# A change to a kernel

A Trainium2 kernel in Tile for eight cores. Each change is traced through the code before it is run; then its result is given, and at the end why.

## The inputs

From the reference program:

~~~python
D_MODEL = 2048
BATCH = 1
SEQ = 256
DEPTH = 1
SSM_EXPAND = 2
SSM_D_INNER = SSM_EXPAND * D_MODEL
SSM_HEAD_DIM = 64
SSM_HEADS = SSM_D_INNER // SSM_HEAD_DIM
SSM_GROUPS = 8
SSM_HEADS_PER_GROUP = SSM_HEADS // SSM_GROUPS
SSM_STATE = 128
SSM_CONV = 4
SSM_CHUNK = 256
SSM_CONV_CH = SSM_D_INNER + 2 * SSM_GROUPS * SSM_STATE
ATT_HEAD_DIM = 64
ATT_HEADS = D_MODEL // (2 * ATT_HEAD_DIM)
ATT_QK = 2 * ATT_HEADS * ATT_HEAD_DIM
ATT_V = ATT_HEADS * 2 * ATT_HEAD_DIM
Q_BLOCK = 128
ROPE_THETA = 10000.0
FFN_HIDDEN = (((8 * D_MODEL + 2) // 3 + 255) // 256) * 256
IN_SIZES = (SSM_D_INNER, SSM_CONV_CH, SSM_HEADS, ATT_QK, ATT_QK, ATT_V, D_MODEL, D_MODEL)
IN_TOTAL = sum(IN_SIZES)
NORM_EPS = 1e-6
SUBLN_EPS = 1e-5
kernel_name = "hybrid_gated_ssd_diffattn_swiglu"
_drawn_inputs = setup_float32
def setup_float32(seed: int = 0) -> dict:
    key = jax.random.key(0)
    ks = jax.random.split(key, 24)
    f32 = jnp.float32
    L = DEPTH
    def normal(k, shape, scale):
        return jax.random.normal(k, shape, f32) * scale
    dt0 = jnp.exp(jax.random.uniform(ks[5], (L, SSM_HEADS), f32, math.log(1e-3), math.log(1e-1)))
    return {
        'x': normal(ks[0], (BATCH, SEQ, D_MODEL), 1.0),
        'mix_norm_w': 1.0 + normal(ks[1], (L, D_MODEL), 0.02),
        'w_in': normal(ks[2], (L, D_MODEL, IN_TOTAL), D_MODEL ** -0.5),
        'conv_w': normal(ks[3], (L, SSM_CONV, SSM_CONV_CH), SSM_CONV ** -0.5),
        'conv_b': normal(ks[4], (L, SSM_CONV_CH), 0.02),
        'dt_bias': dt0 + jnp.log(-jnp.expm1(-dt0)),
        'a_log': jnp.log(jax.random.uniform(ks[6], (L, SSM_HEADS), f32, 1.0, 16.0)),
        'd_skip': 1.0 + normal(ks[7], (L, SSM_HEADS), 0.02),
        'ssm_norm_w': 1.0 + normal(ks[8], (L, SSM_D_INNER), 0.02),
        'w_ssm_proj': normal(ks[9], (L, SSM_D_INNER, D_MODEL), SSM_D_INNER ** -0.5),
        'q_norm_w': 1.0 + normal(ks[10], (L, ATT_HEAD_DIM), 0.02),
        'k_norm_w': 1.0 + normal(ks[11], (L, ATT_HEAD_DIM), 0.02),
        'lambda_q1': normal(ks[12], (L, ATT_HEAD_DIM), 0.1),
        'lambda_k1': normal(ks[13], (L, ATT_HEAD_DIM), 0.1),
        'lambda_q2': normal(ks[14], (L, ATT_HEAD_DIM), 0.1),
        'lambda_k2': normal(ks[15], (L, ATT_HEAD_DIM), 0.1),
        'subln_w': 1.0 + normal(ks[16], (L, 2 * ATT_HEAD_DIM), 0.02),
        'w_attn_proj': normal(ks[17], (L, ATT_V, D_MODEL), ATT_V ** -0.5),
        'w_out': normal(ks[18], (L, D_MODEL, D_MODEL), D_MODEL ** -0.5),
        'ffn_norm_w': 1.0 + normal(ks[19], (L, D_MODEL), 0.02),
        'w_ffn_gate': normal(ks[20], (L, D_MODEL, FFN_HIDDEN), D_MODEL ** -0.5),
        'w_ffn_up': normal(ks[21], (L, D_MODEL, FFN_HIDDEN), D_MODEL ** -0.5),
        'w_ffn_down': normal(ks[22], (L, FFN_HIDDEN, D_MODEL), FFN_HIDDEN ** -0.5),
    }
def setup_float32(seed=0):
    import zlib
    import numpy as np
    out = dict(_drawn_inputs(seed))
    spreads = {}
    factors = {'conv_b': 4.219,
     'd_skip': 8.0,
     'ssm_norm_w': 5.824,
     'q_norm_w': 6.723,
     'k_norm_w': 7.165,
     'lambda_q2': 8.0,
     'subln_w': 7.018,
     'ffn_norm_w': 4.587}
    for name, (base, spread) in spreads.items():
        noise = np.random.default_rng([zlib.crc32(name.encode()), seed]).standard_normal(out[name].shape)
        drawn = base * np.exp(spread * noise) if base else spread * noise
        out[name] = __import__('jax').numpy.asarray(drawn.astype(out[name].dtype))
    for name, factor in factors.items():
        out[name] = (out[name] * factor).astype(out[name].dtype)
    return out
def setup_inputs():
    return {k: jnp.asarray(v).astype(jnp.bfloat16) for k, v in setup_float32(0).items()}
~~~

## The kernel

This version passes the check below. Parts that the changes do not touch are left out, as marked.

~~~python
import numpy as np
from concourse import mybir, bass
from concourse.masks import make_identity
BF = mybir.dt.bfloat16
F32 = mybir.dt.float32
F16 = mybir.dt.float16
AF = mybir.ActivationFunctionType
OP = mybir.AluOpType
AX = mybir.AxisListType
CORES = ("core_a", "core_b", "hbm")
GROUPS = [list(range(8))]
O_Z, O_XS, O_B, O_C, O_DT, O_Q, O_K, O_V, O_GS, O_GA = 0, 4096, 8192, 9216, 10240, 10304, 12352, 14400, 16448, 18496
# ... lines 13 to 26 left out
class Loader:
# ... lines 28 to 31 left out
    def grant(self, n, inst=None):
        self.credit += [inst] * n
        self.pump()
    def pump(self):
        while self.credit and len(self.tiles) < len(self.jobs):
# ... lines 37 to 40 left out
            shape, issue = self.jobs[j]
            t = self.pool.tile([128, 2112], BF, tag="w", name=f"w{j}")
            v = t[:, 0:shape[0] * shape[1]].rearrange("p (a b) -> p a b", b=shape[1])
# ... lines 44 to 46 left out
            self.tiles.append(v)
# ... lines 48 to 54 left out
def body(tc, nc, ins, outs):
    out = outs[0][0]
    rope = nc.inline_tensor(rope_table(), name="rope_tab")
    with tc.sbuf_pool(name="const", bufs=1) as cp, tc.sbuf_pool(name="wts", bufs=RING) as wp, \
            tc.sbuf_pool(name="act", bufs=1) as ap, tc.sbuf_pool(name="tmp", bufs=2) as tp, \
            tc.psum_pool(name="pacc", bufs=3) as pacc, tc.psum_pool(name="ptp", bufs=2) as ptp, \
            tc.psum_pool(name="psm", bufs=3) as psm:
        def acc(shape, name, dt=F32):
            return pacc.tile(shape, dt, tag="acc", name=name)
        def sm(shape, name, dt=F32):
            return psm.tile(shape, dt, tag="sm", name=name)
        def tps(shape, name, dt=BF):
            return ptp.tile(shape, dt, tag="tp", name=name)
        cst = cp.tile([8, 768], BF, name="cst")
        wz = cp.tile([128, 256], BF, name="wz")
        nc.vector.memset(wz[:], 0.0)
# ... lines 71 to 80 stand in the diff
        nc.scalar.dma_start(out=mixr[:], in_=ins["mix_norm_w"][0].rearrange("(r n) -> r n", n=128))
        identf = cp.tile([128, 128], F32, name="identf")
# ... lines 83 to 85 left out
        rstat = cp.tile([128, 2, 4], F32, name="rstat")
        nc.gpsimd.memset(rstat[:], 0.0)
        nhalf = cp.tile([128, 8], F32, name="nhalf")
        nc.gpsimd.memset(nhalf[:], -0.5)
# ... lines 90 to 107 left out
        nc.gpsimd.tensor_tensor(out=selb[:], in0=identf[0:24, 0:8], in1=identf[0:24, 8:16], op=OP.add)
        nc.gpsimd.tensor_tensor(out=selb[:], in0=selb[:], in1=identf[0:24, 16:24], op=OP.add)
        cmask = cp.tile([128, 384], BF, name="cmask")
        nc.gpsimd.tensor_scalar(out=cmask[:, 0:128], in0=upf[:], scalar1=0.25, scalar2=None, op0=OP.mult)
        nc.gpsimd.memset(cmask[:, 128:256], 0.25)
        nc.gpsimd.tensor_copy(out=cmask[:, 256:384], in_=cmask[:, 0:128])
# ... lines 114 to 119 stand in the diff
            names[name] = list(range(len(jobs), len(jobs) + len(js)))
            jobs.extend(js)
        def win(off, kh):
            return ((8, 256), lambda t: [nc.sync.dma_start(out=t, in_=w_in[:, 8 * kh:8 * kh + 8, bass.ds(pid * 256 + off, 256)])])
        def winq(kh):
            def issue(t):
                return [nc.sync.dma_start(out=t[:, :, 0:256], in_=w_in[:, 8 * kh:8 * kh + 8, bass.ds(pid * 256 + O_Q, 256)]),
                        nc.sync.dma_start(out=t[:, :, 256:264], in_=w_in[:, 8 * kh:8 * kh + 8, bass.ds(pid * 8 + O_DT, 8)])]
            return ((8, 264), issue)
        def win512(off, j, kh):
            return ((8, 256), lambda t: [nc.sync.dma_start(out=t, in_=w_in[:, 8 * kh:8 * kh + 8, bass.ds(pid * 512 + (off + 256 * j), 256)])])
        def winbc(kh):
            def issue(t):
                return [nc.sync.dma_start(out=t[:, :, 128 * i:128 * i + 128], in_=w_in[:, 8 * kh:8 * kh + 8, bass.ds(pid * 128 + o, 128)])
                        for i, o in enumerate((O_B, O_C))]
            return ((8, 256), issue)
        def plain(src, k0, c0=0):
            return ((8, 256), lambda t: [nc.sync.dma_start(out=t, in_=src[:, k0:k0 + 8, c0:c0 + 256])])
        add("q", [winq(kh) for kh in range(2)])
        add("k", [win(O_K, kh) for kh in range(2)])
        add("xs0", [win512(O_XS, 0, kh) for kh in range(2)])
        add("xs1", [win512(O_XS, 1, kh) for kh in range(2)])
        add("bc", [winbc(kh) for kh in range(2)])
        add("z0", [win512(O_Z, 0, kh) for kh in range(2)])
# ... lines 144 to 156 stand in the diff
            add(f"g{g}", [plain(wg, 8 * kh, 256 * g) for kh in range(2)])
            add(f"u{g}", [plain(wu, 8 * kh, 256 * g) for kh in range(2)])
        def gu2(kq):
            def issue(t):
                ks = slice(4 * kq, 4 * kq + 4)
# ... lines 162 to 165 left out
        add("gu2", [gu2(i) for i in range(4)])
# ... lines 167 to 172 left out
        add("down", [down(b) for b in range(6)])
        ld = Loader(tc, wp, jobs)
        def W(name, i):
            return ld.tiles[names[name][i]]
        def mark(name, i, inst):
            ld.grant(1, inst)
        def free(name):
            for j in names[name]:
                ld.free(j)
        rt = cp.tile([128, 2, 96], F32, name="rt")
        qkw = cp.tile([128, 2, 64], BF, name="qkw")
        dtb = cp.tile([128, 8], BF, name="dtb")
# ... lines 185 to 192 left out
        small = {
# ... lines 194 to 196 left out
            2: [(dtb[:], ins["dt_bias"][0].partition_broadcast(128)),
# ... lines 198 to 208 left out
            11: [(xo[:], lambda: xin[:, :, bass.ds(pid * 256, 256)])],
        }
        for j in range(WIN):
            ld.grant(1)
# ... lines 213 to 215 left out
        for _ in range(13):
# ... lines 217 to 219 left out
        for _ in range(13):
# ... lines 221 to 223 left out
        junk = ap.tile([128, 1024], BF, name="junk", tag="M1")
        junk2 = ap.tile([128, 1024], BF, name="junk2", tag="D1")
        def stat(eng, hf, c0, c1, i):
            if eng == "a":
                nc.scalar.activation(out=junk[:, 0:c1 - c0], in_=xt[:, hf, c0:c1], func=AF.Square, accum_out=rstat[:, hf, i:i + 1])
            else:
# ... lines 230 to 244 stand in the diff
        for hf in range(2):
            norm_h(hf)
        for hf in range(2):
            for cq in range(4):
# ... lines 249 to 253 left out
                if cq % 2 == 0 or (hf, cq) == (0, 3):
                    nc.vector.tensor_tensor(out=o, in0=t[:], in1=mixw[:, 4 * cq:4 * cq + 4].unsqueeze(2).broadcast_to([128, 4, 128]), op=OP.mult)
                else:
                    for j in range(4):
                        nc.scalar.activation(out=o[:, j, :], in_=t[:, j, :], func=AF.Copy, scale=mixw[:, 4 * cq + j:4 * cq + j + 1])
        T1 = cp.tile([128, 2, 2, 64], F16, name="T1")
        T2 = cp.tile([128, 2, 2, 64], F16, name="T2")
        for hf in range(2):
            def bc(c0):
                return rt[:, hf, c0:c0 + 32].unsqueeze(1).broadcast_to([128, 2, 32])
# ... lines 264 to 266 left out
            nc.gpsimd.tensor_tensor(out=T2[:, hf, :, 32:64], in0=qkw[:, :, 0:32], in1=bc(32), op=OP.mult)
        qkT = ap.tile([128, 4, 256], F16, name="qkT")
# ... lines 269 to 274 stand in the diff
            qp = acc([128, 264], f"qp{hf}")
            for k in range(16):
# ... lines 277 to 300 stand in the diff
                s = slice(4 * a, 4 * a + 4)
                nc.vector.tensor_tensor(out=m1[:, s, :], in0=qn[:, s, :], in1=T1[:, hf, a, :].unsqueeze(1).broadcast_to([128, 4, 64]), op=OP.mult)
                nc.vector.tensor_tensor(out=m2[:, s, 0:32], in0=qn[:, s, 32:64], in1=T2[:, hf, a, 0:32].unsqueeze(1).broadcast_to([128, 4, 32]), op=OP.mult)
                nc.vector.tensor_tensor(out=m2[:, s, 32:64], in0=qn[:, s, 0:32], in1=T2[:, hf, a, 32:64].unsqueeze(1).broadcast_to([128, 4, 32]), op=OP.mult)
            qr = tp.tile([128, 512], F16, name="qr", tag="c4")
            nc.vector.tensor_tensor(out=qr[:], in0=m1[:].rearrange("p s d -> p (s d)"), in1=m2[:].rearrange("p s d -> p (s d)"), op=OP.add)
            return qr
# ... lines 308 to 311 left out
            nc.scalar.activation(out=qkT[:, :, 128 * hf:128 * hf + 128], in_=t[:], func=AF.Copy)
# ... lines 313 to 319 stand in the diff
        for b in range(6):
# ... lines 321 to 323 left out
        conv_i = lambda tap, blk: cc[:, blk, tap:tap + 1]
# ... lines 325 to 329 left out
        nc.scalar.activation(out=ea[:], in_=alg[:], func=AF.Exp)
        dts = ap.tile([128, 2, 8], F32, name="dts")
        dtx = ap.tile([128, 2, 8], F32, name="dtx")
        nc.vector.tensor_scalar(out=dtx[:], in0=dtr[:], scalar1=-1.0, scalar2=None, op0=OP.mult)
        nc.vector.tensor_tensor(out=dtx[:], in0=dtx[:], in1=dtr[:], op=OP.min)
        nc.scalar.activation(out=dtx[:], in_=dtx[:], func=AF.Exp)
        nc.scalar.activation(out=dtx[:], in_=dtx[:], func=AF.Ln, bias=one1[:])
        nc.vector.scalar_tensor_tensor(out=dts[:], in0=dtr[:], scalar=0.0, in1=dtx[:], op0=OP.max, op1=OP.add)
# ... lines 338 to 340 left out
        nc.vector.scalar_tensor_tensor(out=dA[:], in0=dts[:], scalar=-1.0, in1=ea[:].unsqueeze(1).broadcast_to([128, 2, 8]), op0=OP.mult, op1=OP.mult)
        def bank(name):
            return acc([128, 512], name)[:, 0:256]
        def proj_blk(name, b):
            p = bank(f"p_{name}{b}")
            for k in range(16):
                m = nc.tensor.matmul(p, lhsT=W(name, k // 8)[:, k % 8, 128 * b:128 * b + 128], rhs=hT[:, k, :], start=(k == 0), stop=(k == 15))
                if b == 1 and k % 8 == 7:
                    mark(name, k // 8, m)
                    ld.free(names[name][k // 8])
            return p
        xbc = ap.tile([128, 6, 256], BF, name="xbc")
        def conv_evac(p, blk):
            a = tp.tile([128, 256], F32, name="conv_a", bufs=3)
            nc.scalar.activation(out=a[:], in_=p, func=AF.Identity, scale=conv_i(3, blk), bias=conv_i(4, blk))
            for tap in (2, 1, 0):
                sh = 3 - tap
# ... lines 358 to 364 stand in the diff
            kv = 128 * (qh + 1)
            scs = [sm([128, 256], "sc0"), sm([128, 256], "sc1")]
            nm = tp.tile([128, 2], F32, name="nm")
            for s in range(2):
                sc = scs[s]
                rows = slice(64 * s, 64 * s + 64)
                nc.tensor.matmul(sc[:, 0:kv], lhsT=qkT[rows, h, 128 * qh:128 * qh + 128], rhs=qkT[rows, 2 + h, 0:kv], start=True, stop=False)
                nc.tensor.matmul(sc[:, kv - 128:kv], lhsT=ident[:], rhs=mbias[:], start=False, stop=True)
                nc.vector.tensor_reduce(out=nm[:, s:s + 1], in_=sc[:, 0:kv], axis=AX.X, op=OP.max)
            nc.vector.tensor_scalar(out=nm[:], in0=nm[:], scalar1=-0.125, scalar2=None, op0=OP.mult)
            pr = tp.tile([128, 2, 256], BF, name="pr")
# ... lines 376 to 387 stand in the diff
            for kb in range(qh + 1):
                nc.tensor.transpose(out=t[:, kb, :], in_=scored[h, qh][:, 128 * kb:128 * kb + 128], identity=ident[:])
            nc.scalar.activation(out=wT[:, h, 0:qh + 1, 128 * qh:128 * qh + 128], in_=t[:, 0:qh + 1, :], func=AF.Copy)
        def allgather(dst, src, pattern, stream=None):
            with tc.collective(replica_groups=GROUPS, shared_outs=[dst], sems=1, stream=stream) as c:
                (recv,) = c.sems
# ... lines 394 to 405 stand in the diff
        nc.vector.tensor_copy(out=a3[:, :, 0:8], in_=acs[:])
# ... lines 407 to 412 stand in the diff
        for hf in range(2):
            nc.tensor.transpose(out=atp[:, 128 * hf:128 * hf + 128], in_=a3[:, hf, :], identity=ident[:])
        aT = ap.tile([24, 256], BF, name="aT")
# ... lines 416 to 423 stand in the diff
                h = 2 * hp + i
# ... lines 425 to 438 stand in the diff
        lvv = lv[:].rearrange("p (a b) n -> p a b n", b=2)
        nc.gpsimd.tensor_tensor(out=lp[:], in0=lvv[:, :, 0, :], in1=lvv[:, :, 1, :], op=OP.mult)
        ls = cp.tile([128, 2], F32, name="ls")
        nc.vector.tensor_reduce(out=ls[:], in_=lp[:], axis=AX.X, op=OP.add)
        nc.scalar.activation(out=ls[:], in_=ls[:], func=AF.Exp)
        nlam = cp.tile([128, 1], F32, name="nlam")
        nc.vector.scalar_tensor_tensor(out=nlam[:], in0=ls[:, 1:2], scalar=-0.2, in1=ls[:, 0:1], op0=OP.add, op1=OP.subtract)
# ... lines 446 to 452 stand in the diff
            th = tp.tile([128, 256], F32, name="conv_t", tag="conv_t")
            nc.scalar.activation(out=th[:], in_=p, func=AF.Tanh, scale=0.5)
            nc.vector.scalar_tensor_tensor(out=sz[:, blk, :], in0=th[:], scalar=1.0, in1=p, op0=OP.add, op1=OP.mult)
        xdt = ap.tile([128, 2, 512], BF, name="xdt")
        def xdt_tr(hf):
            t = tps([128, 4, 128], "xstp")
            for b in range(4):
# ... lines 460 to 465 stand in the diff
        xdt_tr(0)
        xdt_tr(1)
        cbp = sm([128, 384], "cbp")
        nc.tensor.matmul(cbp[:, 0:256], lhsT=xbc[:, 4, 0:128], rhs=xbc[:, 5, :], start=True, stop=True)
        nc.tensor.matmul(cbp[:, 256:384], lhsT=xbc[:, 4, 128:256], rhs=xbc[:, 5, 128:256], start=True, stop=True)
        cbm = ap.tile([128, 384], BF, name="cbm")
# ... lines 472 to 483 stand in the diff
        y2 = ap.tile([128, 4, 256], BF, name="y2")
        ysq = ap.tile([128, 4, 256], BF, name="ysq")
        def ssd_y(bp):
            yp = sm([128, 2, 256], "yp")
            for i in range(2):
                for e in range(2):
                    h = 2 * (2 * bp + i) + e
                    o = yp[64 * e:64 * e + 64, i, :]
                    nc.tensor.matmul(o, lhsT=xdt[:, 0, 64 * h:64 * h + 64], rhs=M0[:, h, :], start=True, stop=False, skip_group_check=True)
                    nc.tensor.matmul(o[:, 128:256], lhsT=xdt[:, 1, 64 * h:64 * h + 64], rhs=M1[:, h, :], start=False, stop=True, skip_group_check=True)
            for i in range(2):
                b = 2 * bp + i
                nc.vector.scalar_tensor_tensor(out=y2[:, b, :], in0=xbc[:, b, :], scalar=dskf[:, b:b + 1], in1=yp[:, i, :], op0=OP.mult, op1=OP.add)
        def yz(bp):
            s = slice(2 * bp, 2 * bp + 2)
            nc.vector.tensor_tensor(out=y2[:, s, :], in0=y2[:, s, :], in1=sz[:, s, :], op=OP.mult)
            nc.scalar.activation(out=ysq[:, s, :], in_=y2[:, s, :], func=AF.Square)
# ... lines 501 to 508 left out
        def bcast_rows(r, name, n=128):
            o = sm([128, r.shape[-1], 128], name)
            for i in range(r.shape[-1]):
                nc.tensor.matmul(o[:, i, :], lhsT=r[:, i:i + 1].broadcast_to([128, 128]), rhs=identf[:], start=True, stop=True)
            return o
        yaall, ya_t = [None] * 2, {}
        def att_o(hf):
            ts = slice(128 * hf, 128 * hf + 128)
            oT = tps([128, 2, 128], f"oT{hf}", F32)
            for h in range(2):
                for kb in range(hf + 1):
                    nc.tensor.matmul(oT[:, h, :], lhsT=vs[:, kb, 128 * h:128 * h + 128], rhs=wT[:, h, kb, ts], start=(kb == 0), stop=(kb == hf))
            osq = tp.tile([128, 2, 128], BF, name="osq")
            oTs = tp.tile([128, 2, 128], F32, name="oTs", tag="c1")
            nc.scalar.activation(out=osq[:], in_=oT[:], func=AF.Square)
            nc.scalar.activation(out=oTs[:], in_=oT[:], func=AF.Copy)
            ya_t[hf] = (oTs, osq)
        def att_r(hf):
            oTs, osq = ya_t[hf]
            osp = sm([128, 2], f"osp{hf}")
            for h in range(2):
                nc.tensor.matmul(osp[:, h:h + 1], lhsT=osq[:, h, :], rhs=ones[:, 0:1], start=True, stop=True)
            orr = tp.tile([128, 2], F32, name="orr")
            rsqrt(orr[:], osp[:], 1.0 / 128, 1e-5)
            ya_t[hf] = (oTs, orr)
        def ya_send(hf):
            oTs, orr = ya_t[hf]
            ob = bcast_rows(orr[:], f"ob{hf}")
# ... lines 537 to 544 stand in the diff
        pz = proj_blk("z1", 0)
        z_evac(pz, 2)
        wtr(1, 1)
        att_o(0)
# ... lines 549 to 552 left out
        att_r(0)
        tg = ap.tile([128, 2, 2, 256], BF, name="tg")
        def gate(name, i, hf):
            ts = slice(128 * hf, 128 * hf + 128)
# ... lines 557 to 560 left out
            nc.scalar.activation(out=tg[:, i, :, ts], in_=pg, func=AF.Tanh, scale=0.5)
# ... lines 562 to 566 left out
        for hf in range(2):
            for b in range(4):
# ... lines 569 to 588 stand in the diff
        xop = tps([128, 2, 256], "xop")
        for hf in range(2):
# ... lines 591 to 594 left out
        def ssm_part(hf):
            ts = slice(128 * hf, 128 * hf + 128)
            ps = acc([128, 2, 128], f"ps{hf}")
# ... lines 598 to 604 stand in the diff
                            ld.free(names["ssm"][k // 8])
                if j == 0:
                    yield
            ms = tp.tile([128, 2, 128], F32, name="ms", tag="c3")
            nc.vector.scalar_tensor_tensor(out=ms[:], in0=tg[:, 1, :, ts], scalar=1.0, in1=ps[:], op0=OP.add, op1=OP.mult)
            mgs["s", hf] = ms
            yield
        def att_part(hf):
            ts = slice(128 * hf, 128 * hf + 128)
            pa = acc([128, 2, 128], f"pa{hf}")
# ... lines 615 to 622 stand in the diff
            ma = tp.tile([128, 2, 128], F32, name="ma", tag="c4")
            nc.vector.scalar_tensor_tensor(out=ma[:], in0=tg[:, 0, :, ts], scalar=1.0, in1=pa[:], op0=OP.add, op1=OP.mult)
            mgs["a", hf] = ma
        def mg_send(hf):
            mg = tp.tile([128, 2, 128], BF, name="mg")
            nc.vector.tensor_tensor(out=mg[:], in0=mgs["a", hf][:], in1=mgs["s", hf][:], op=OP.add)
            mga = ap.tile([128, 8, 2, 128], BF, name=f"mgall{hf}", tag=f"yaall{hf}")
            allgather(mga[:], mg[:], "R p b t -> S p R b t", "b")
# ... lines 631 to 633 left out
        def out_part(hf, mga):
            ts = slice(128 * hf, 128 * hf + 128)
            px = acc([128, 2, 128], f"px{hf}")
            for j in range(2):
# ... lines 638 to 645 stand in the diff
            nc.vector.scalar_tensor_tensor(out=x2[:], in0=px[:], scalar=0.5, in1=xoT[:, :, ts], op0=OP.mult, op1=OP.add)
            xw = tp.tile([128, 2, 128], BF, name="xw")
            for j in range(2):
                nc.vector.tensor_scalar(out=xw[:, j, :], in0=x2[:, j, :], scalar1=cc[:, 4 + j, 5:6], scalar2=None, op0=OP.mult)
            xsq = tp.tile([128, 2, 128], BF, name="xsq")
            nc.scalar.activation(out=xsq[:], in_=x2[:], func=AF.Square)
            xb = ap.tile([128, 2, 128], BF, name=f"x2b{hf}")
            nc.vector.tensor_copy(out=xb[:], in_=x2[:])
            x2b[hf] = xb
            return xw, xsq
        def x2_send(hf, xw, xsq):
            xq = sm([128, 1], "xq")
            for j in range(2):
                nc.tensor.matmul(xq[:], lhsT=xsq[:, j, :], rhs=ones[:, 0:1], start=(j == 0), stop=(j == 1))
            xqs = tp.tile([128, 1], F32, name="xqs")
            nc.vector.tensor_copy(out=xqs[:], in_=xq[:])
            xa = xall[:, hf]
            qa = ap.tile([128, 8, 1], F32, name=f"qall{hf}")
            with tc.collective(replica_groups=GROUPS, shared_outs=[xa, qa[:]], sems=2) as c:
                r0, r1_ = c.sems
                i0 = c.remote_dma_broadcast_einops(xa, xw[:], remote_sem=r0, repeat="R p b t -> S p R b t")
                i1 = c.remote_dma_broadcast_einops(qa[:], xqs[:], remote_sem=r1_, repeat="R p f -> S p R f")
                c.wait_inc(r0, i0, acquire=[xa])
                c.wait_inc(r1_, i1, acquire=[qa[:]])
            x2all[hf] = xa
            fr = tp.tile([128, 1], F32, name="fr")
            nc.vector.tensor_reduce(out=fr[:], in_=qa[:].rearrange("p r o -> p (r o)"), axis=AX.X, op=OP.add)
            rsqrt(fr[:], fr[:], 1.0 / 2048, 1e-6)
            frs[hf] = fr
        def fr_bcast(hf):
            fb = sm([128, 128], "fb")
            nc.tensor.matmul(fb[:], lhsT=frs[hf][:].broadcast_to([128, 128]), rhs=identf[:], start=True, stop=True)
            fs = ap.tile([128, 128], F32, name=f"frs{hf}")
            nc.scalar.activation(out=fs[:], in_=fb[:], func=AF.Copy)
            frs[hf] = fs
        for _ in ssm_part(0):
# ... lines 682 to 695 stand in the diff
        aall = [[ap.tile([128, 8, n, 128], BF, name=f"aall{hf}_{i}", tag=tags[hf][i]) for i, n in enumerate((4, 2))] for hf in range(2)]
        def ffn01_mm(g, hf):
            p = acc([128, 4, 128], f"pf{g}{hf}")
            for b in range(4):
# ... lines 700 to 707 stand in the diff
            return p
        def ffn01_act(p, g, hf):
            gn = tp.tile([128, 4, 128], F32, name="gn", tag="t2a")
            nc.vector.tensor_tensor(out=gn[:], in0=p[:], in1=frs[hf][:].unsqueeze(1).broadcast_to([128, 4, 128]), op=OP.mult)
            sg = tp.tile([128, 2, 128], F32, name="sg")
            nc.scalar.activation(out=sg[:], in_=gn[:, 0:2, :], func=AF.Silu)
            nc.vector.tensor_tensor(out=aT_[hf][:, 2 * g:2 * g + 2, :], in0=sg[:], in1=gn[:, 2:4, :], op=OP.mult)
        def ffn2(hf):
            p = acc([128, 3, 128], f"pf2{hf}")
            for b, c0 in enumerate((0, 256, 128)):
# ... lines 718 to 725 stand in the diff
            nc.vector.tensor_tensor(out=gn[:, 0:3, :], in0=p[:], in1=frs[hf][:].unsqueeze(1).broadcast_to([128, 3, 128]), op=OP.mult)
            gh = tp.tile([64, 128], F32, name="gh")
            nc.vector.tensor_copy(out=gh[:], in_=gn[64:128, 2, :])
            sg = tp.tile([128, 2, 128], F32, name="sg")
            nc.scalar.activation(out=sg[:, 0, :], in_=gn[:, 0, :], func=AF.Silu)
            nc.scalar.activation(out=sg[0:64, 1, :], in_=gn[0:64, 2, :], func=AF.Silu)
            nc.vector.tensor_tensor(out=aT_[hf][:, 4, :], in0=sg[:, 0, :], in1=gn[:, 1, :], op=OP.mult)
            nc.vector.tensor_tensor(out=aT_[hf][0:64, 5, :], in0=sg[0:64, 1, :], in1=gh[:], op=OP.mult)
            nc.vector.tensor_copy(out=aT_[hf][64:128, 5, :], in_=aT_[hf][0:64, 5, :])
        def a_send(hf, i):
            src = aT_[hf][:, 0:4, :] if i == 0 else aT_[hf][:, 4:6, :]
            allgather(aall[hf][i][:], src, "R p b t -> S p R b t", "cd"[i])
# ... lines 738 to 740 left out
        px1 = out_part(1, mga1)
        p10 = ffn01_mm(1, 0)
# ... lines 743 to 756 stand in the diff
            pair = aall[hf][1][64:128, :, 1, :].rearrange("p (r e) t -> p r e t", e=2)
            nc.vector.tensor_copy(out=pair[:, :, 0, :], in_=pair[:, :, 1, :])
            oall = ap.tile([128, 8, 256], BF, name=f"oall{hf}", tag=f"yaall{hf}")
            for c0, c1 in ((0, 256),) if hf == 0 else ((0, 128), (128, 256)):
                n = c1 - c0
                po = acc([128, 512], f"po{hf}{c0}")
                for j in range(n // 128):
                    nc.tensor.matmul(po[:, 128 * j:128 * j + 128], lhsT=x2b[hf][:, c0 // 128 + j, :], rhs=ident[:], start=(j == 0), stop=False, skip_group_check=True)
                for b in range(6):
                    for r in range(8 if b < 5 else 4):
                        a = aall[hf][0][:, r, b, :] if b < 4 else aall[hf][1][:, r if b == 4 else 2 * r, b - 4, :]
# ... lines 768 to 773 stand in the diff
~~~

## The check

Each version is built for the chip and then run in the instruction-level simulator with its race detector on. The run must end, and the outputs must be finite and agree with the reference within bounds. A version can fail by a data race, a semaphore race, a deadlock, NaN or inf, wrong values, a read of memory that it has not written, or a refusal by the build. The simulator fills memory that was never written with NaN and refuses most reads of bytes that still belong to an earlier tile. Tile gives a tile its slot at its first write; tiles of one tag take their slots in the order in which the code first writes them, while other ready work may be reordered; a deadlock over slots is found when the kernel is built.

## Change 1, to the kernel above

~~~diff
--- before.py
+++ after.py
@@ -71,10 +71,10 @@
         nc.vector.memset(cst[:], 0.0)
         xt = ap.tile([128, 2, 2048], BF, name="xt", tag="big8a")
         xin = ins["x"][0].rearrange("(t p) d -> p t d", p=128)
-        xpieces = [(0, 0, 1024), (0, 1024, 2048)] + [(1, 512 * i, 512 * i + 512) for i in range(4)]
+        for hf in range(2):
+            for c0 in (0, 1024):
+                nc.sync.dma_start(out=xt[:, hf, c0:c0 + 1024], in_=xin[:, hf, c0:c0 + 1024])
         pid = nc.sync.partition_id()
-        for hf, c0, c1 in xpieces:
-            (nc.sync if hf else nc.scalar).dma_start(out=xt[:, hf, c0:c1], in_=xin[:, hf, c0:c1])
         warm_act = cp.tile([128, 1], F32, name="warm_act")
         nc.scalar.activation(out=warm_act[:], in_=wz[:, 0:1], func=AF.Exp)
         mixr = cp.tile([16, 128], BF, name="mixr")
@@ -114,6 +114,9 @@
         def rsqrt(o, i, scale, eps):
             nc.vector.tensor_scalar(out=o, in0=i, scalar1=scale, scalar2=eps, op0=OP.mult, op1=OP.add)
             nc.gpsimd.tensor_tensor(out=o, in0=o, in1=nhalf[:, 0:o.shape[-1]], op=OP.pow)
+        def rsqrt_pool(o, i, scale, eps):
+            nc.gpsimd.tensor_scalar(out=o, in0=i, scalar1=scale, scalar2=eps, op0=OP.mult, op1=OP.add)
+            nc.gpsimd.tensor_tensor(out=o, in0=o, in1=nhalf[:, 0:o.shape[-1]], op=OP.pow)
         w_in = ins["w_in"][0].rearrange("(k p) n -> p k n", p=128)
         jobs, names = [], {}
         def add(name, js):
@@ -144,13 +147,13 @@
         add("z1", [win512(O_Z, 1, kh) for kh in range(2)])
         add("v", [win(O_V, kh) for kh in range(2)])
         add("gs", [win(O_GS, kh) for kh in range(2)])
-        add("ga", [win(O_GA, kh) for kh in range(2)])
         watt = ins["w_attn_proj"][0].rearrange("(k p) n -> p k n", p=128)
         wssm = ins["w_ssm_proj"][0].rearrange("(k p) n -> p k n", p=128)
         wo = ins["w_out"][0].rearrange("(k p) n -> p k n", p=128)
         wg = ins["w_ffn_gate"][0].rearrange("(k p) n -> p k n", p=128)
         wu = ins["w_ffn_up"][0].rearrange("(k p) n -> p k n", p=128)
         add("ssm", [plain(wssm, 8 * i) for i in range(4)])
+        add("ga", [win(O_GA, kh) for kh in range(2)])
         add("att", [plain(watt, 8 * i) for i in range(2)])
         add("out", [plain(wo, 8 * i) for i in range(2)])
         for g in range(2):
@@ -230,15 +233,11 @@
                 nc.vector.scalar_tensor_tensor(out=junk2[:, 0:c1 - c0], in0=xt[:, hf, c0:c1], scalar=1.0, in1=xt[:, hf, c0:c1], op0=OP.mult, op1=OP.mult, accum_out=rstat[:, hf, i:i + 1])
         hT = ap.tile([128, 16, 256], F16, name="hT", tag="big8b")
         def norm_h(hf):
-            if hf == 0:
-                stat("v", 0, 0, 1024, 0)
-                stat("a", 0, 1024, 2048, 1)
-            else:
-                for i in range(4):
-                    stat("va"[i % 2], 1, 512 * i, 512 * i + 512, i)
+            stat("v", hf, 0, 1024, 0)
+            stat("a", hf, 1024, 2048, 1)
             rx = tp.tile([128, 1], F32, name="rx")
-            nc.vector.tensor_reduce(out=rx[:], in_=rstat[:, hf, :], axis=AX.X, op=OP.add)
-            rsqrt(rx[:], rx[:], 1.0 / 2048, 1e-6)
+            nc.gpsimd.tensor_tensor(out=rx[:], in0=rstat[:, hf, 0:1], in1=rstat[:, hf, 1:2], op=OP.add)
+            rsqrt_pool(rx[:], rx[:], 1.0 / 2048, 1e-6)
             for c in range(2):
                 nc.vector.tensor_scalar(out=xh[:, hf, 1024 * c:1024 * c + 1024], in0=xt[:, hf, 1024 * c:1024 * c + 1024], scalar1=rx[:], scalar2=None, op0=OP.mult)
         xh = ap.tile([128, 2, 2048], F16, name="xh", tag="D0")
@@ -269,6 +268,13 @@
         dtr = ap.tile([128, 2, 8], F32, name="dtr")
         qrs = []
         kps = [sm([128, 256], f"kp{hf}") for hf in range(2)]
+        def qk_stat(hf, a, src):
+            qsq = tp.tile([128, 4, 64], F32, name="qsq", tag="t2a")
+            nc.scalar.activation(out=qsq[:], in_=src, func=AF.Square)
+            rq = tp.tile([128, 4], F32, name="rq", bufs=4)
+            nc.vector.tensor_reduce(out=rq[:], in_=qsq[:], axis=AX.X, op=OP.add)
+            rsqrt_pool(rq[:], rq[:], 1.0 / 64, 1e-6)
+            return rq
         def qk_proj(hf):
             kp = kps[hf]
             ts = slice(128 * hf, 128 * hf + 128)
@@ -277,24 +283,19 @@
                 m = nc.tensor.matmul(qp[:], lhsT=hT[:, k, ts], rhs=W("q", k // 8)[:, k % 8, :], start=(k == 0), stop=(k == 15))
                 if hf == 1 and k % 8 == 7:
                     mark("q", k // 8, m)
+            srcs = [t[:, 0:256].rearrange("p (s d) -> p s d", d=64) for t in (qp, kp)]
+            nc.vector.tensor_tensor(out=dtr[:, hf, :], in0=qp[:, 256:264], in1=dtb[:], op=OP.add)
+            rqs = [qk_stat(hf, 0, srcs[0])]
             for k in range(16):
                 m = nc.tensor.matmul(kp[:], lhsT=hT[:, k, ts], rhs=W("k", k // 8)[:, k % 8, :], start=(k == 0), stop=(k == 15))
                 if hf == 1 and k % 8 == 7:
                     mark("k", k // 8, m)
-            nc.vector.tensor_tensor(out=dtr[:, hf, :], in0=qp[:, 256:264], in1=dtb[:], op=OP.add)
-            return qp
-        def qk_norm(hf, qp):
-            kp = kps[hf]
-            srcs = [qp[:, 0:256].rearrange("p (s d) -> p s d", d=64), kp[:].rearrange("p (s d) -> p s d", d=64)]
-            qsq = tp.tile([128, 8, 64], F32, name="qsq", tag="t2a")
-            rq = tp.tile([128, 8], F32, name="rq")
-            for a in range(2):
-                nc.scalar.activation(out=qsq[:, 4 * a:4 * a + 4, :], in_=srcs[a], func=AF.Square)
-            nc.vector.tensor_reduce(out=rq[:], in_=qsq[:], axis=AX.X, op=OP.add)
-            rsqrt(rq[:], rq[:], 1.0 / 64, 1e-6)
+            rqs.append(qk_stat(hf, 1, srcs[1]))
+            return srcs, rqs
+        def qk_norm(hf, srcs, rqs):
             qn = tp.tile([128, 8, 64], F16, name="qn", tag="c3")
             for a in range(2):
-                nc.vector.tensor_tensor(out=qn[:, 4 * a:4 * a + 4, :], in0=srcs[a], in1=rq[:, 4 * a:4 * a + 4].unsqueeze(2).broadcast_to([128, 4, 64]), op=OP.mult)
+                nc.vector.tensor_tensor(out=qn[:, 4 * a:4 * a + 4, :], in0=srcs[a], in1=rqs[a][:].unsqueeze(2).broadcast_to([128, 4, 64]), op=OP.mult)
             m1 = tp.tile([128, 8, 64], F16, name="m1", tag="c1")
             m2 = tp.tile([128, 8, 64], F16, name="m2", tag="c2")
             for a in range(2):
@@ -313,7 +314,7 @@
         qps = [qk_proj(0), qk_proj(1)]
         free("q")
         free("k")
-        qrs = [qk_norm(hf, qps[hf]) for hf in range(2)]
+        qrs = [qk_norm(0, *qps[0]), None]
         dskf = cp.tile([128, 4], F32, name="dskf")
         nc.gpsimd.tensor_scalar(out=dskf[:], in0=dsk[:], scalar1=0.5, scalar2=None, op0=OP.mult)
         cps = tps([128, 6, 8], "cps")
@@ -358,7 +359,11 @@
                 nc.vector.scalar_tensor_tensor(out=a[:, sh:256], in0=p[:, 0:256 - sh], scalar=conv_i(tap, blk), in1=a[:, sh:256], op0=OP.mult, op1=OP.add)
             th = tp.tile([128, 256], F32, name="conv_t", tag="conv_t")
             nc.scalar.activation(out=th[:], in_=a[:], func=AF.Tanh, scale=0.5)
-            nc.vector.scalar_tensor_tensor(out=xbc[:, blk, :], in0=th[:], scalar=1.0, in1=a[:], op0=OP.add, op1=OP.mult)
+            if blk < 4:
+                nc.gpsimd.tensor_tensor(out=th[:], in0=th[:], in1=a[:], op=OP.mult)
+                nc.gpsimd.tensor_tensor(out=xbc[:, blk, :], in0=th[:], in1=a[:], op=OP.add)
+            else:
+                nc.vector.scalar_tensor_tensor(out=xbc[:, blk, :], in0=th[:], scalar=1.0, in1=a[:], op0=OP.add, op1=OP.mult)
         wT = ap.tile([128, 2, 2, 256], BF, name="wT")
         scored = {}
         def scores(h, qh):
@@ -376,12 +381,16 @@
             rs = tp.tile([128, 2], F32, name="rs")
             for s in range(2):
                 nc.scalar.activation(out=pr[:, s, 0:kv], in_=scs[s][:, 0:kv], func=AF.Exp, scale=0.125, bias=nm[:, s:s + 1], accum_out=rs[:, s:s + 1])
+            scored[h, qh] = (pr, rs)
+        def scores_fin(h, qh):
+            kv = 128 * (qh + 1)
+            pr, rs = scored[h, qh]
             ri = tp.tile([128, 2], F32, name="ri")
             nc.vector.reciprocal(out=ri[:], in_=rs[:])
             nc.vector.tensor_tensor(out=ri[:, 1:2], in0=ri[:, 1:2], in1=nlam[:], op=OP.mult)
             wt = tp.tile([128, 256], BF, name="wt", bufs=4)
-            nc.vector.tensor_scalar(out=pr[:, 1, 0:kv], in0=pr[:, 1, 0:kv], scalar1=ri[:, 1:2], scalar2=None, op0=OP.mult)
-            nc.vector.scalar_tensor_tensor(out=wt[:, 0:kv], in0=pr[:, 0, 0:kv], scalar=ri[:, 0:1], in1=pr[:, 1, 0:kv], op0=OP.mult, op1=OP.add)
+            nc.gpsimd.tensor_tensor(out=pr[:, :, 0:kv], in0=pr[:, :, 0:kv], in1=ri[:].unsqueeze(2).broadcast_to([128, 2, kv]), op=OP.mult)
+            nc.gpsimd.tensor_tensor(out=wt[:, 0:kv], in0=pr[:, 0, 0:kv], in1=pr[:, 1, 0:kv], op=OP.add)
             scored[h, qh] = wt
         def wtr(h, qh):
             t = tps([128, 2, 128], "wtp")
@@ -394,12 +403,15 @@
                 inc = c.remote_dma_broadcast_einops(dst, src, remote_sem=recv, repeat=pattern)
                 c.wait_inc(recv, inc, acquire=[dst])
         conv_evac(proj_blk("xs0", 0), 0)
+        qrs[1] = qk_norm(1, *qps[1])
         conv_evac(proj_blk("xs0", 1), 1)
         acp = sm([128, 2, 8], "acp")
         nc.tensor.matmul(acp[:, 0, :], lhsT=upf[:], rhs=dA[:, 0, :], start=True, stop=True)
         nc.tensor.matmul(acp[:, 1, :], lhsT=onesf[:], rhs=dA[:, 0, :], start=True, stop=False)
         nc.tensor.matmul(acp[:, 1, :], lhsT=upf[:], rhs=dA[:, 1, :], start=False, stop=True)
         acs = ap.tile([128, 2, 8], F32, name="acs")
+        hp_ = tc.high_priority(offset=400)
+        hp_.__enter__()
         nc.vector.tensor_copy(out=acs[:], in_=acp[:])
         a3 = ap.tile([128, 2, 24], BF, name="a3")
         r1 = ap.tile([128, 2, 8], F32, name="r1")
@@ -407,6 +419,9 @@
         nc.vector.tensor_tensor(out=r1[:], in0=acs[:], in1=a3[:, :, 0:8], op=OP.subtract)
         nc.vector.tensor_copy(out=a3[:, :, 8:16], in_=r1[:])
         nc.vector.tensor_tensor(out=a3[:, :, 16:24], in0=r1[:], in1=a3[:, :, 8:16], op=OP.subtract)
+        nacs = ap.tile([128, 2, 8], F32, name="nacs")
+        nc.vector.tensor_scalar(out=nacs[:], in0=acs[:], scalar1=-1.0, scalar2=None, op0=OP.mult)
+        hp_.__exit__(None, None, None)
         conv_evac(proj_blk("xs1", 0), 2)
         qk_tr(0, qrs[0])
         atp = tps([24, 256], "atp")
@@ -416,8 +431,8 @@
         nc.scalar.activation(out=aT[:], in_=atp[:], func=AF.Copy)
         conv_evac(proj_blk("xs1", 1), 3)
         qk_tr(1, qrs[1])
-        D0 = ap.tile([128, 8, 256], F32, name="D0", tag="D0")
-        D1 = ap.tile([128, 8, 128], F32, name="D1", tag="D1")
+        M0 = ap.tile([128, 8, 256], BF, name="M0", tag="M0")
+        M1 = ap.tile([128, 8, 128], BF, name="M1", tag="M1")
         def decay(hp):
             ab = sm([128, 2, 256], "ab")
             for i in range(2):
@@ -425,14 +440,8 @@
                 nc.tensor.matmul(ab[:, i, :], lhsT=selb[:, h:h + 1].broadcast_to([24, 128]), rhs=aT[:], start=True, stop=True)
             for i in range(2):
                 h = 2 * hp + i
-                nc.scalar.activation(out=D0[:, h, :], in_=ab[:, i, :], func=AF.Relu, scale=-1.0, bias=acs[:, 0, h:h + 1])
-                nc.scalar.activation(out=D1[:, h, :], in_=ab[:, i, 128:256], func=AF.Relu, scale=-1.0, bias=acs[:, 1, h:h + 1])
-        M0 = ap.tile([128, 8, 256], BF, name="M0", tag="M0")
-        M1 = ap.tile([128, 8, 128], BF, name="M1", tag="M1")
-        def dexp(q):
-            hs = slice(4 * q, 4 * q + 4)
-            nc.scalar.activation(out=M0[:, hs, :], in_=D0[:, hs, :], func=AF.Exp, scale=-1.0)
-            nc.scalar.activation(out=M1[:, hs, :], in_=D1[:, hs, :], func=AF.Exp, scale=-1.0)
+                nc.scalar.activation(out=M0[:, h, :], in_=ab[:, i, :], func=AF.Exp, bias=nacs[:, 0, h:h + 1])
+                nc.scalar.activation(out=M1[:, h, :], in_=ab[:, i, 128:256], func=AF.Exp, bias=nacs[:, 1, h:h + 1])
         conv_evac(proj_blk("bc", 0), 4)
         decay(0)
         lp = cp.tile([128, 2, 64], F32, name="lp")
@@ -446,7 +455,7 @@
         scores(0, 0)
         conv_evac(proj_blk("bc", 1), 5)
         decay(1)
-        dexp(0)
+        scores_fin(0, 0)
         scores(0, 1)
         sz = ap.tile([128, 4, 256], BF, name="sz")
         def z_evac(p, blk):
@@ -460,6 +469,7 @@
                 nc.tensor.transpose(out=t[:, b, :], in_=xbc[:, b, 128 * hf:128 * hf + 128], identity=ident[:])
             nc.vector.tensor_tensor(out=xdt[:, hf, :].rearrange("p (h d) -> p h d", d=64), in0=t[:].rearrange("p b (h d) -> p (b h) d", d=64), in1=dth[:, hf, :].unsqueeze(2).broadcast_to([128, 8, 64]), op=OP.mult)
         z_evac(proj_blk("z0", 0), 0)
+        scores_fin(0, 1)
         wtr(0, 0)
         decay(2)
         scores(1, 0)
@@ -472,12 +482,12 @@
         nc.vector.tensor_tensor(out=cbm[:], in0=cbp[:], in1=cmask[:], op=OP.mult)
         def dmul(q):
             hs = slice(4 * q, 4 * q + 4)
-            nc.vector.tensor_tensor(out=M0[:, hs, :], in0=M0[:, hs, :], in1=cbm[:, 0:256].unsqueeze(1).broadcast_to([128, 4, 256]), op=OP.mult)
-            nc.vector.tensor_tensor(out=M1[:, hs, :], in0=M1[:, hs, :], in1=cbm[:, 256:384].unsqueeze(1).broadcast_to([128, 4, 128]), op=OP.mult)
+            nc.vector.scalar_tensor_tensor(out=M0[:, hs, :], in0=M0[:, hs, :], scalar=1.0, in1=cbm[:, 0:256].unsqueeze(1).broadcast_to([128, 4, 256]), op0=OP.min, op1=OP.mult)
+            nc.vector.scalar_tensor_tensor(out=M1[:, hs, :], in0=M1[:, hs, :], scalar=1.0, in1=cbm[:, 256:384].unsqueeze(1).broadcast_to([128, 4, 128]), op0=OP.min, op1=OP.mult)
         dmul(0)
         z_evac(proj_blk("z0", 1), 1)
         decay(3)
-        dexp(1)
+        scores_fin(1, 0)
         dmul(1)
         scores(1, 1)
         wtr(0, 1)
@@ -537,8 +547,9 @@
             ya = tp.tile([128, 2, 128], BF, name="ya")
             nc.vector.scalar_tensor_tensor(out=ya[:], in0=oTs[:], scalar=subw[:], in1=ob[:], op0=OP.mult, op1=OP.mult)
             yaall[hf] = ap.tile([128, 8, 2, 128], BF, name=f"yaall{hf}", tag=f"yaall{hf}")
-            allgather(yaall[hf][:], ya[:], "R p b t -> S p R b t", "b")
+            allgather(yaall[hf][:], ya[:], "R p b t -> S p R b t", "bd"[hf])
         v_proj(0)
+        scores_fin(1, 1)
         wtr(1, 0)
         ssd_y(0)
         yz(0)
@@ -569,20 +580,20 @@
                 nc.tensor.matmul(ysp[:, hf:hf + 1], lhsT=ysq[:, b, 128 * hf:128 * hf + 128], rhs=ones[:, 0:1], start=(b == 0), stop=(b == 3))
         yr = ap.tile([128, 2], F32, name="yr")
         rsqrt(yr[:], ysp[:], 1.0 / 2048, 1e-5)
+        att_o(1)
         ya_send(0)
         gate("gs", 1, 0)
+        att_r(1)
         yrb = bcast_rows(yr[:], "yrb")
         yall = ap.tile([128, 2, 8, 4, 128], BF, name="yall", tag="yall")
         def y_send(hf):
             ysend = tp.tile([128, 4, 128], BF, name="ysend", tag="c2")
             for b in range(4):
                 nc.vector.scalar_tensor_tensor(out=ysend[:, b, :], in0=y2[:, b, 128 * hf:128 * hf + 128], scalar=nw[:, b:b + 1], in1=yrb[:, hf, :], op0=OP.mult, op1=OP.mult)
-            allgather(yall[:, hf], ysend[:], "R p b t -> S p R b t", None)
+            allgather(yall[:, hf], ysend[:], "R p b t -> S p R b t", (None, "c")[hf])
         y_send(0)
-        att_o(1)
+        y_send(1)
         gate("ga", 0, 0)
-        att_r(1)
-        y_send(1)
         gate("gs", 1, 1)
         ya_send(1)
         xoT = ap.tile([128, 2, 256], BF, name="xoT")
@@ -598,7 +609,7 @@
             for j in range(2):
                 for k in range(32):
                     m = nc.tensor.matmul(ps[:, j, :], lhsT=W("ssm", k // 8)[:, k % 8, 128 * j:128 * j + 128], rhs=yall[:, hf, k // 4, k % 4, :], start=(k == 0), stop=(k == 31))
-                    if (hf, j, k) in ((0, 0, 7), (0, 0, 23), (1, 0, 31), (1, 1, 15)):
+                    if (hf, j, k) in ((0, 1, 15), (1, 0, 31), (1, 1, 31)):
                         ld.grant(1, m)
                     if j == 1 and k % 8 == 7:
                         if hf == 1:
@@ -615,8 +626,6 @@
             for j in range(2):
                 for k in range(16):
                     m = nc.tensor.matmul(pa[:, j, :], lhsT=W("att", k // 8)[:, k % 8, 128 * j:128 * j + 128], rhs=yaall[hf][:, k // 2, k % 2, :], start=(k == 0), stop=(k == 15))
-                    if (hf, j, k) == (1, 0, 7):
-                        ld.grant(1, m)
                     if j == 1 and k % 8 == 7:
                         if hf == 1:
                             ld.free(names["att"][k // 8])
@@ -638,8 +647,6 @@
                 for k in range(16):
                     m = nc.tensor.matmul(px[:, j, :], lhsT=W("out", k // 8)[:, k % 8, 128 * j:128 * j + 128], rhs=mga[:, k // 2, k % 2, :], start=(k == 0), stop=(k == 15))
                     if j == 1 and k % 8 == 7:
-                        if hf == 1 and k == 7:
-                            ld.grant(1, m)
                         if hf == 1:
                             ld.free(names["out"][k // 8])
             x2 = tp.tile([128, 2, 128], F32, name="x2")
@@ -682,14 +689,12 @@
             pass
         att_part(0)
         mga0 = mg_send(0)
+        for _ in ssm_part(1):
+            pass
+        px0 = out_part(0, mga0)
         gate("ga", 0, 1)
+        x2_send(0, *px0)
         att_part(1)
-        px0 = out_part(0, mga0)
-        s1 = ssm_part(1)
-        next(s1)
-        x2_send(0, *px0)
-        for _ in s1:
-            pass
         mga1 = mg_send(1)
         aT_ = [ap.tile([128, 6, 128], BF, name=f"aT{hf}") for hf in range(2)]
         tags = (("D0", "D1"), ("big8a", "M0"))
@@ -700,8 +705,8 @@
                 nm = f"g{g}" if b < 2 else f"u{g}"
                 for k in range(16):
                     m = nc.tensor.matmul(p[:, b, :], lhsT=W(nm, k // 8)[:, k % 8, 128 * (b % 2):128 * (b % 2) + 128], rhs=x2all[hf][:, k // 2, k % 2, :], start=(k == 0), stop=(k == 15))
-                    if k == 15 and (g, hf, b) in ((0, 0, 1), (0, 0, 3), (1, 0, 2), (1, 0, 3), (0, 1, 1)):
-                        ld.grant(1, m)
+                    if k == 15 and (g, hf, b) in ((0, 0, 2), (1, 0, 2), (1, 0, 3), (0, 1, 2), (0, 1, 3), (1, 1, 0), (1, 1, 1), (1, 1, 2)):
+                        ld.grant(2 if (g, hf) == (0, 0) else 1, m)
                     if b % 2 == 1 and k % 8 == 7:
                         if hf == 1:
                             ld.free(names[nm][k // 8])
@@ -718,8 +723,6 @@
                 for k in range(16):
                     m = nc.tensor.matmul(p[:, b, :], lhsT=W("gu2", k // 4)[:, k % 4, c0:c0 + 128], rhs=x2all[hf][:, k // 2, k % 2, :], start=(k == 0), stop=(k == 15))
                     if b == 2 and k % 4 == 3:
-                        if k == 15 and hf == 0:
-                            ld.grant(1, m)
                         if hf == 1:
                             ld.free(names["gu2"][k // 4])
             gn = tp.tile([128, 4, 128], F32, name="gn", tag="t2a")
@@ -743,14 +746,14 @@
         x2_send(1, *px1)
         ffn01_act(p10, 1, 0)
         a_send(0, 0)
-        ffn2(0)
-        a_send(0, 1)
         p01 = ffn01_mm(0, 1)
         fr_bcast(1)
         ffn01_act(p01, 0, 1)
         p11 = ffn01_mm(1, 1)
         ffn01_act(p11, 1, 1)
         a_send(1, 0)
+        ffn2(0)
+        a_send(0, 1)
         ffn2(1)
         a_send(1, 1)
         for hf in range(2):
@@ -768,6 +771,8 @@
                         nc.tensor.matmul(po[:, 0:n], lhsT=a, rhs=W("down", b)[:, r, c0:c1], start=False, stop=(b == 5 and r == 3), skip_group_check=True)
                 os_ = tp.tile([128, n], BF, name=f"os{n}")
                 nc.vector.tensor_copy(out=os_[:], in_=po[:, 0:n])
-                op = oall[:, :, :] if hf == 0 else ap.tile([128, 8, 128], BF, name=f"oall1{c0}", tag=("D1", "M1")[c0 // 128])[:]
+                op = oall[:] if hf == 0 else ap.tile([128, 8, 128], BF, name=f"oall1{c0}", tag=("M1", "M0")[c0 // 128])[:]
                 allgather(op, os_[:], "R p n -> S p R n", (None if c0 else "b"))
-                nc.sync.dma_start(out=out[128 * hf:128 * hf + 128, :].rearrange("p (r n) -> p r n", r=8)[:, :, c0:c1], in_=op)
+                if hf == 1:
+                    nc.vector.tensor_copy(out=oall[:, :, c0:c1], in_=op)
+            nc.sync.dma_start(out=out[128 * hf:128 * hf + 128, :], in_=oall[:].rearrange("p r n -> p (r n)"))
~~~

### Trace

1. Hunks in diff order.
 - `xt` loads become four sync DMAs.
 - `rsqrt_pool` is added, on GpSimd.
 - Jobs `ga` move behind `ssm`.
 - `norm_h` uses two stats per half and `rstat[:, hf, 0:2]`.
 - `qk_stat` is split off per source (tags `t2a`, `rq` with bufs 4), and `qk_norm(1)` is called later.
 - `conv_evac` ends on GpSimd for `blk < 4`.
 - `scores` is split into `scores` and `scores_fin`, with its tail on GpSimd.
 - The `acs`/`a3` block runs at high priority, and `nacs` is new.
 - `D0`/`D1` tiles and `dexp` are removed, and `decay` writes `M0`/`M1` directly. `dmul` gains a `min`.
 - Streams for `ya` and `y` change, and `att_o(1)`, `att_r(1)`, `y_send(1)` move earlier.
 - Loader grants move.
 - The order of `ssm_part(1)`, `out_part(0)`, gate `ga`, `ffn2(0)` changes.
 - The output goes through `oall`, with `oall1` in tags `M1`/`M0`, and one DMA per half.

2. Norm: does `rx` miss a partial sum? Pieces 0:1024 and 1024:2048 cover all 2048 columns, in `rstat` slots 0 and 1, and the GpSimd add takes exactly those. The operands `rstat`, `rx`, `nhalf` are SBUF tiles, so GpSimd may touch them. `junk` is 1024 wide, and each stat is 1024 wide.

3. `qk_stat`: ScalarE squares PSUM into SBUF `qsq`, VectorE reduces it, and GpSimd gets only `rq`. Four `rq` are live (two halves, two sources) against bufs=4. `nhalf[:, 0:4]` lies inside 8 columns. `dtb` is loaded by the `small` list before use.

4. Could the late `qk_norm(1)` lock the PSUM slots? Tag `acc` has 3: qp0, qp1, p_xs00. The fourth, p_xs01, waits for qp0, whose readers end in `qk_norm(0)`, which needs none of it. Tag `sm`: kp0, kp1, `acp`; the next, `ab`, needs kp0, released by the same norm. `scs` then needs kp1, released by `qk_norm(1)`, emitted before `acp`. `qr` (`c4`, 2 slots) holds half 0 until `qk_tr(0)` and half 1 until `qk_tr(1)`. No cycle.

5. `conv_evac`: th·a + a equals (th+1)·a. `th` and `a` are SBUF F32 and `xbc` is SBUF BF, so GpSimd is legal. The first product overwrites `th` in place, elementwise, and Tile orders its reader.

6. Scores: the calls run (0,0), fin, (0,1), fin, (1,0), fin, (1,1), fin, so at most one `pr`/`rs` pair is unfinished against 2 slots. Each `wtr(h, qh)` comes after its `scores_fin(h, qh)`; the last is `scores_fin(1, 1)` after `v_proj(0)`, and `wtr(1, 1)` follows the z1 block. `nlam` is computed before `scores(0, 0)`. The product with `ri` broadcast over `[128, 2, kv]` covers both maps; with kv=128 only written columns are used. The extra BF rounding of map 0 is small.

7. Decay. Previously the exponent was −relu(acs−ab), at most 0. Now it is ab−acs with `bias=nacs`. For causal pairs it is the same. For a non-causal pair in a block the exponent is a positive sum over up to 127 steps: with a near 10 and dt near 0.08 that is about 100, above fp32's 88.7. So does +Inf arise in `M0`? Very probably for some heads; the Trainium skill gives Exp overflow far positive.

8. Does that Inf reach a product with a zero mask as NaN? `dmul` computes `op0=OP.min` with 1.0 first, then `op1=OP.mult` by `cbm`: min(Inf, 1) = 1, and 1·0 = 0 where `cmask` is zero. The only reader of `M0` before the matmul is `dmul`; slices 0:4 come after decay(0), decay(1), and 4:8 after decay(3). No NaN and nothing infinite goes further. A checker that refuses an infinite intermediate would object here; the check text asks for finite outputs, so this stays the open risk.

9. `nacs` is written from `acs` before `decay(0)`, and `a3` keeps its three-part split. `high_priority` wraps the writes of `acs`, `a3`, `r1` and `nacs`; tiles of one tag take their slots in the order in which the code first writes them, so no tag order is affected.

10. Attention order: `att_o(1)` needs `vs` for both halves and `wT` at qh=1. `wtr(0, 1)` and `wtr(1, 1)` are earlier. The `v_proj(1)` call is not printed, but it must precede line 569 or sit after 590; the old `att_o(1)` stood within 569–588, whose printed lines hold no such call, so it lies earlier. `oTs` (`c1`, 2 slots) serves both halves.

11. Loader. Old explicit grants: ssm 4, att 1, out 1, ffn01 5, ffn2 1 = 12. New: ssm 3, ffn01 2+7 = 9, total 12. Jobs number 46 in both versions. The old one reaches `down`'s last tile, so initial grants plus marks give at least 34, and with at most 20 marks `WIN` is at least 14.

12. Is any tile read before it is granted? `ga` is now 22–23: by its first gate, 14 + 16 marks = 30 are there. Counts: 37 after ga, 39 after ffn01(0,0), 41, 43, 46. `gu2` ends at 39 and `down` at 45, so both are covered.

13. Ring slots: `RING` is not printed. Tried at 14, job 32 needs tile 18, 33–35 need 19–21, and 36–37 need `ga` 22–23. Those releases come from `ssm_part(1)` and the second gate, none of which needs jobs 32 or later. The last, 43–45, need 29–31, freed in ffn01(0,1). No circle.

14. Reordering: `tg[:, 0]` of half 1 is written by `gate("ga", 0, 1)` before `att_part(1)`; `tg[:, 1]` before `ssm_part(1)`. `ms` (`c3`) has two slots. `ffn2(0)` stays before `a_send(0, 1)` and before the down loop, and `aT_[0]` columns 4:6 are written in it. Collectives stay in the same program order on all cores; how a stream is served is not printed.

15. Output: `oall1` takes `M1` (2048 B in a 2048 B slot) and `M0` (2048 B in 4096 B). `M0` last held `aall[1][1]`, whose last readers, the `po` matmuls at c0=128, precede `os_` and the gather. `oall` at hf=1 gets both halves by copy before its single DMA. The flattening "p (r n)" gives column 256·r + n.

16. Weighing: the riskiest new access is the unclamped Exp into `M0`/`M1`, closed by `op0=OP.min` ahead of the mask. Slots, grants and tags close; the stream arguments remain a lesser unknown. The forecast is a pass, with an infinite intermediate as the main doubt.

Verdict before the run: it passes the check (chance of passing: 67 in 100).

### Result

The version produced NaN or inf.

~~~text
concourse.bass_interp.WorkerFailure: Worker process crashed during simulation: 1 (exit code 1), 2 (exit code 1), 3 (exit code 1), 4 (exit code 1), 5 (exit code 1), 6 (exit code 1), 7 (exit code 1), 8 (exit code 1)
Worker 1 raised bass_rust.NonfiniteError: dt.float32@ab_737_set:[[512, 128], [1, 256]]_acted has 693 nonfinite elements, 2.1148681640625%
(The other workers' errors are in this exception's `raised`, and on stderr.)
~~~

## Trying a fix

Step 7 foresaw it: 693 of the 128 x 256 float32 results of `ab`'s `_acted` Exp for `M0` are nonfinite. Step 8's `min` in `dmul` comes too late. A repair must bound the exponent before each Exp; `M1` has the same slip. Clamping in PSUM needs no `D0`/`D1`.

~~~diff
--- before.py
+++ after.py
@@ -441,5 +441,7 @@
             for i in range(2):
                 h = 2 * hp + i
+                nc.vector.tensor_scalar(out=ab[:, i, :], in0=ab[:, i, :], scalar1=acs[:, 0, h:h + 1], scalar2=None, op0=OP.min)
                 nc.scalar.activation(out=M0[:, h, :], in_=ab[:, i, :], func=AF.Exp, bias=nacs[:, 0, h:h + 1])
+                nc.vector.tensor_scalar(out=ab[:, i, 128:256], in0=ab[:, i, 128:256], scalar1=acs[:, 1, h:h + 1], scalar2=None, op0=OP.min)
                 nc.scalar.activation(out=M1[:, h, :], in_=ab[:, i, 128:256], func=AF.Exp, bias=nacs[:, 1, h:h + 1])
         conv_evac(proj_blk("bc", 0), 4)
~~~

min(ab, acs) - acs is never positive, so both Exps stay at or below 1. The cumulative sums fall, so the first clamp leaves what the second needs, and `M0` is read before columns 128:256 are clamped again. Tile orders these in-place fp32 PSUM writes, and no tile is added. The main risk is a fault that the early stop hid: streams, moved grants, or the new output path. Chance of passing: 77 in 100.

The patched version passed the check.

The run shows that no Exp gives an infinity any more and that nothing hidden by the early stop fails the check; that no exponent is positive follows from the code. The try's words "`M0` is read" are wrong: it is `ab` that the Exp for `M0` reads before columns 128:256 are clamped again. The patched version was not run on a chip. The patch cures the overflow, and `D0` and `D1` stay removed. It adds two VectorE clamps per head, and the `M1` Exp waits for a clamp that waits for the `M0` Exp. `op0=OP.min` in `dmul` could now go; no run tested that, or either clamp alone.

## Why change 1 failed

The check lists "NaN or inf" as a failure, and the run shows that this covers an intermediate result. Before the change, Relu of the negated difference protected the Exp.

On a chip only the checker objects: by the code, an infinite or huge value becomes min(value, 1) = 1 and is multiplied by the zero of `cmask` (not run).

The trace in hindsight. Step 8 went wrong. Step 7 had already reached the fault, but step 8 took `op0=OP.min` to make it harmless and left it only as "the open risk", stating that "the check text asks for finite outputs". The step weighed only that sentence and not the list of failures, which names "NaN or inf" without limiting it to the outputs.

The order was printed: `func=AF.Exp` writes `M0` in `decay`, and the minimum comes only in `dmul`.

Step 16 carried the error on by calling the access closed. The recounted numbers hold: 46 jobs, 12 explicit grants before and after, and slot sizes of 2048 B and 4096 B in step 15. The trace claimed no second fault.

To carry over. When a change drops a clamp ahead of an Exp and moves it behind, evaluate the masked-out elements at the Exp itself: under a check that refuses infinities on the way, a later minimum or zero mask comes too late.
